# Gated short- and conformer-convolution layer with FFN for prompt and sample tokens

A Trainium2 kernel in Tile, and a series of changes to it. Each change is traced through the code, then its result is given.

The kernel keeps features on partitions and all 320 tokens on the free axis, and runs one layer as a sequence of units, each multiplying a block of weight columns into one or two PSUM banks. Weights arrive in `raw` tiles (five slots); ScalarE rounds them to `whi`, VectorE forms the remainder `wlo` (three slots each), and `prod` issues three matmuls per contraction chunk and bank. `run_group` interleaves the first three units while `x_chunk` transposes the input and `x_squares` sums its squares, so that the RMS factor `rb` can be applied after the matmuls. Each unit's `post` evacuates its banks, and the width-31 depthwise convolution and the layer norm run as background tasks through `pump`. Tracked tile dependencies order all data; `tc.issue_after` adds only placement within one engine's stream.

## The reference

~~~python
import jax, jax.numpy as jnp
from jax import lax
import numpy as np
D_MODEL = 2048
BATCH = 1
SEQ = 256
DEPTH = 1
DEC_BATCH = 8
DEC_SEQ = 8
PAST_LEN = 2048
PAGE_SIZE = 128
D_A = D_MODEL
D_B = D_MODEL
CONV_A_WIDTH = 3
CONV_B_WIDTH = 31
D_FF = ((8 * D_MODEL // 3 + 255) // 256) * 256
RMS_EPS = 1e-6
LN_EPS = 1e-5
IN_SPLITS = [D_A, 2 * D_A, 3 * D_A, 3 * D_A + D_B, 3 * D_A + 2 * D_B, 3 * D_A + 2 * D_B + D_MODEL]
N_IN = 3 * D_A + 2 * D_B + 2 * D_MODEL
kernel_name = "hybrid_shortconv_conformerconv_decode_step"
def _rmsnorm(x, g):
    xf = x.astype(jnp.float32)
    y = xf * lax.rsqrt(jnp.mean(xf * xf, axis=-1, keepdims=True) + RMS_EPS)
    return (y * g.astype(jnp.float32)).astype(x.dtype)
def _layernorm(x, g, b):
    xf = x.astype(jnp.float32)
    mu = jnp.mean(xf, axis=-1, keepdims=True)
    xc = xf - mu
    var = jnp.mean(xc * xc, axis=-1, keepdims=True)
    y = xc * lax.rsqrt(var + LN_EPS) * g.astype(jnp.float32) + b.astype(jnp.float32)
    return y.astype(x.dtype)
def _causal_depthwise(x, buf, w):
    width, ch = w.shape
    xp = jnp.concatenate([buf.astype(x.dtype), x], axis=1)
    y = lax.conv_general_dilated(
        xp, w.astype(x.dtype)[:, None, :], window_strides=(1,), padding='VALID',
        dimension_numbers=('NWC', 'WIO', 'NWC'), feature_group_count=ch)
    return y, xp[:, xp.shape[1] - (width - 1):]
def _layer(x, buf_a, buf_b, norm_mix_g, w_in, conv_a_w, w_out_a, conv_b_w, conv_b_bias,
           ln_b_g, ln_b_b, w_out_b, w_o, norm_ffn_g, w_gate, w_up, w_down):
    h = _rmsnorm(x, norm_mix_g)
    proj = jnp.einsum('btd,dn->btn', h, w_in)
    b_a, c_a, v_a, glu_a, glu_b, gate_a, gate_b = jnp.split(proj, IN_SPLITS, axis=-1)
    conv_a, new_a = _causal_depthwise(c_a * v_a, buf_a, conv_a_w)
    y_a = jnp.einsum('btc,cd->btd', b_a * conv_a, w_out_a)
    u = glu_a * jax.nn.sigmoid(glu_b)
    conv_b, new_b = _causal_depthwise(u, buf_b, conv_b_w)
    z = jax.nn.silu(_layernorm(conv_b + conv_b_bias, ln_b_g, ln_b_b))
    y_b = jnp.einsum('btc,cd->btd', z, w_out_b)
    merged = jax.nn.sigmoid(gate_a) * y_a + jax.nn.sigmoid(gate_b) * y_b
    x = x + jnp.einsum('btd,de->bte', merged, w_o)
    h2 = _rmsnorm(x, norm_ffn_g)
    ff = jax.nn.silu(jnp.einsum('btd,df->btf', h2, w_gate)) * jnp.einsum('btd,df->btf', h2, w_up)
    x = x + jnp.einsum('btf,fd->btd', ff, w_down)
    return x, new_a, new_b
def setup_inputs(seed: int = 0) -> dict:
    key = jax.random.key(seed)
    ks = jax.random.split(key, 20)
    f32 = jnp.float32
    nrm = lambda k, shape, scale: jax.random.normal(k, shape, f32) * scale
    return {
        "x_prompt": nrm(ks[0], (BATCH, SEQ, D_MODEL), 1.0),
        "x_sample": nrm(ks[1], (DEC_BATCH, DEC_SEQ, D_MODEL), 1.0),
        "state_conv_a": nrm(ks[2], (DEPTH, DEC_BATCH, CONV_A_WIDTH - 1, D_A), 0.5),
        "state_conv_b": nrm(ks[3], (DEPTH, DEC_BATCH, CONV_B_WIDTH - 1, D_B), 0.5),
        "norm_mix_g": 1.0 + nrm(ks[4], (DEPTH, D_MODEL), 0.02),
        "w_in": nrm(ks[5], (DEPTH, D_MODEL, N_IN), D_MODEL ** -0.5),
        "conv_a_w": nrm(ks[6], (DEPTH, CONV_A_WIDTH, D_A), CONV_A_WIDTH ** -0.5),
        "w_out_a": nrm(ks[7], (DEPTH, D_A, D_MODEL), D_A ** -0.5),
        "conv_b_w": nrm(ks[8], (DEPTH, CONV_B_WIDTH, D_B), CONV_B_WIDTH ** -0.5),
        "conv_b_bias": nrm(ks[9], (DEPTH, D_B), 0.02),
        "ln_b_g": 1.0 + nrm(ks[10], (DEPTH, D_B), 0.02),
        "ln_b_b": nrm(ks[11], (DEPTH, D_B), 0.02),
        "w_out_b": nrm(ks[12], (DEPTH, D_B, D_MODEL), D_B ** -0.5),
        "w_o": nrm(ks[13], (DEPTH, D_MODEL, D_MODEL), D_MODEL ** -0.5),
        "norm_ffn_g": 1.0 + nrm(ks[14], (DEPTH, D_MODEL), 0.02),
        "w_gate": nrm(ks[15], (DEPTH, D_MODEL, D_FF), D_MODEL ** -0.5),
        "w_up": nrm(ks[16], (DEPTH, D_MODEL, D_FF), D_MODEL ** -0.5),
        "w_down": nrm(ks[17], (DEPTH, D_FF, D_MODEL), D_FF ** -0.5),
        "final_norm_g": 1.0 + nrm(ks[18], (D_MODEL,), 0.02),
    }
def reference(x_prompt, x_sample, state_conv_a, state_conv_b, norm_mix_g, w_in, conv_a_w, w_out_a,
              conv_b_w, conv_b_bias, ln_b_g, ln_b_b, w_out_b, w_o, norm_ffn_g, w_gate, w_up, w_down,
              final_norm_g):
    xp, xs = x_prompt, x_sample
    pa, pb, sa, sb = [], [], [], []
    for l in range(DEPTH):
        params = (norm_mix_g[l], w_in[l], conv_a_w[l], w_out_a[l], conv_b_w[l], conv_b_bias[l],
                  ln_b_g[l], ln_b_b[l], w_out_b[l], w_o[l], norm_ffn_g[l], w_gate[l], w_up[l], w_down[l])
        zero_a = jnp.zeros((xp.shape[0], CONV_A_WIDTH - 1, D_A), xp.dtype)
        zero_b = jnp.zeros((xp.shape[0], CONV_B_WIDTH - 1, D_B), xp.dtype)
        xp, na, nb = _layer(xp, zero_a, zero_b, *params)
        pa.append(na)
        pb.append(nb)
        xs, ma, mb = _layer(xs, state_conv_a[l], state_conv_b[l], *params)
        sa.append(ma)
        sb.append(mb)
    y_prompt = _rmsnorm(xp, final_norm_g)
    y_sample = _rmsnorm(xs, final_norm_g)
    return (y_prompt, y_sample, jnp.stack(pa), jnp.stack(pb), jnp.stack(sa), jnp.stack(sb))
_drawn_inputs = setup_inputs
def setup_inputs(seed=0):
    import zlib
    import numpy as np
    out = dict(_drawn_inputs(seed))
    spreads = {}
    factors = {'conv_b_bias': 4.284,
     'ln_b_g': 7.909,
     'ln_b_b': 8.0,
     'norm_ffn_g': 4.273,
     'final_norm_g': 2.845}
    for name, (base, spread) in spreads.items():
        noise = np.random.default_rng([zlib.crc32(name.encode()), seed]).standard_normal(out[name].shape)
        drawn = base * np.exp(spread * noise) if base else spread * noise
        out[name] = __import__('jax').numpy.asarray(drawn.astype(out[name].dtype))
    for name, factor in factors.items():
        out[name] = (out[name] * factor).astype(out[name].dtype)
    return out
~~~

## The kernel

This version passes the check below.

~~~python
from contextlib import ExitStack
import concourse.bass as bass
import concourse.tile as tile
from concourse import mybir
from concourse.masks import make_identity
from concourse._compat import with_exitstack
F32 = mybir.dt.float32
F32R = mybir.dt.float32r
I32 = mybir.dt.int32
AF = mybir.ActivationFunctionType
ALU = mybir.AluOpType
PSUM = bass.MemoryType.PSUM
P = 128
D = 2048
NC = D // P
T = 320
TP = 256
SB, SS = 8, 8
TS = SB * SS
WA, WB = 3, 31
DFF = 5632
NF = DFF // P
RMS_EPS = 1e-6
LN_EPS = 1e-5
KP = 4
NB = 256
RAW_BUFS = 5
SPL_BUFS = 3
SLOTS = 100
DMA_AHEAD = 4
SPL_AHEAD = 2
@with_exitstack
def trunk_kernel(ctx: ExitStack, tc: tile.TileContext, a):
    nc = tc.nc
    ve, ac, te = nc.vector, nc.scalar, nc.tensor
    const = ctx.enter_context(tc.tile_pool(name="const", bufs=1))
    io = ctx.enter_context(tc.tile_pool(name="io", bufs=3))
    wp = ctx.enter_context(tc.tile_pool(name="wp", bufs=SPL_BUFS))
    cp = ctx.enter_context(tc.tile_pool(name="cp", bufs=SLOTS))
    sm = ctx.enter_context(tc.tile_pool(name="sm", bufs=1))
    ps_acc = ctx.enter_context(tc.tile_pool(name="ps_acc", bufs=6, space=PSUM))
    ps_t = ctx.enter_context(tc.tile_pool(name="ps_t", bufs=2, space=PSUM))
    uid = [0]
    def nm(s):
        uid[0] += 1
        return f"{s}_{uid[0]}"
    def slot(s, dt=F32, shape=(P, T)):
        return cp.tile(list(shape), dt, tag="c", name=nm(s))
    def iot(s, rows=P):
        return io.tile([rows, D], F32, tag="io", name=nm(s))
    def pst(s, shape=(P, 512)):
        return ps_t.tile(list(shape), F32, tag="t", name=nm(s))
    xv = [a["x_prompt"][0, 0:P], a["x_prompt"][0, P:TP], a["x_sample"].rearrange("b t d -> (b t) d")]
    blk = [(0, P), (P, P), (2 * P, TS)]
    HD = D // 2
    xt = [iot("xt") for _ in range(3)]
    def load_x(c0, c1, queues):
        hs = slice(c0 * P, c1 * P)
        for i, q in enumerate(queues):
            q.dma_start(out=xt[i][: blk[i][1], hs], in_=xv[i][:, hs])
    sp, aq = nc.sync, nc.scalar
    nc.gpsimd.memset(xt[2][TS:P, :], 0.0)
    grow = const.tile([NC, P], F32, name="grow")
    aq.dma_start(out=grow, in_=a["norm_mix_g"].rearrange("o (c p) -> (o c) p", p=P))
    load_x(0, 2, (sp, aq, aq))
    idle = slot("idle", F32R)
    ve.memset(idle.bitcast(F32), 0.0)
    o = pst("spin")
    for _ in range(10):
        first = te.matmul(o[:, :T], idle[:, 0:P], idle, start=True, stop=True, skip_group_check=True).ins
    ident = const.tile([P, P], F32, name="ident")
    make_identity(nc, ident)
    ones = const.tile([P, P], F32, name="ones")
    nc.gpsimd.memset(ones, 1.0)
    warm = const.tile([P, 1], F32, name="warm")
    ac.activation(out=warm, in_=ones[:, 0:1], func=AF.Sigmoid)
    gmix = const.tile([P, NC], F32, name="gmix")
    with tc.issue_after(first):
        pp = pst("pp")
        te.transpose(out=pp[:, 0:NC], in_=grow, identity=ident[:NC, :NC])
    gm = ve.tensor_copy(out=gmix, in_=pp[:, 0:NC]).ins
    prow = const.tile([P, 5, P], F32, name="prow")
    prm = const.tile([P, 5 * P], F32, name="prm")
    def load_params():
        r0 = 16
        for n, rows in (("norm_ffn_g", 16), ("conv_b_bias", 16), ("ln_b_g", 16), ("ln_b_b", 16)):
            nc.sync.dma_start(out=prow[r0 : r0 + rows, 0, :], in_=a[n].rearrange("o (c p) -> (o c) p", p=P))
            r0 += rows
        nc.sync.dma_start(out=prow[0:16, 0, :], in_=a["final_norm_g"].rearrange("(c p) -> c p", p=P))
        nc.sync.dma_start(out=prow[80:128, 0, :], in_=a["conv_a_w"].rearrange("o j (c p) -> (o j c) p", p=P))
        cbv = a["conv_b_w"].rearrange("o j (c p) -> (o j c) p", p=P)
        nc.sync.dma_start(out=prow[:, 1:4, :], in_=cbv[0:384].rearrange("(t q) p -> q t p", q=P))
        nc.sync.dma_start(out=prow[0:112, 4, :], in_=cbv[384:496])
    def turn_params():
        pp = pst("pp")
        for t in range(4):
            te.transpose(out=pp[:, t * P : (t + 1) * P], in_=prow[:, t, :], identity=ident)
        ve.tensor_copy(out=prm[:, 0:512], in_=pp)
        pp = pst("pp")
        te.transpose(out=pp[:, 0:112], in_=prow[0:112, 4, :], identity=ident[:112, :112])
        ve.tensor_copy(out=prm[:, 512:624], in_=pp[:, 0:112])
    def col(i):
        return prm[:, i : i + 1]
    g_mix = lambda c: gmix[:, c : c + 1]
    g_fin = lambda c: col(c)
    g_ffn = lambda c: col(16 + c)
    b_cb = lambda c: col(32 + c)
    g_ln = lambda c: col(48 + c)
    b_ln = lambda c: col(64 + c)
    w_ca = lambda j, c: col(80 + j * 16 + c)
    w_cb = lambda j, c: col(128 + j * 16 + c)
    pieces = []
    units = []
    def unit(w, n0, k0, nk, acts, post, nj=2):
        u = {"post": post, "acts": acts, "nk": nk, "nj": nj, "pieces": []}
        for k in range(0, nk, KP):
            q = {"w": w, "n0": n0, "k0": k0 + k, "ka": k, "n": min(KP, nk - k), "nb": nj * P}
            u["pieces"].append(len(pieces))
            pieces.append(q)
        units.append(u)
    def group(specs):
        us = []
        for w, n0, acts, post in specs:
            us.append({"post": post, "acts": acts, "nk": NC, "nj": 2, "pieces": []})
            units.append(us[-1])
        for k in range(0, NC, KP):
            for u, (w, n0, _, _) in zip(us, specs):
                u["pieces"].append(len(pieces))
                pieces.append({"w": w, "n0": n0, "k0": k, "ka": k, "n": KP, "nb": NB})
        return us
    nload = [0]
    after_load = {}
    last_load = [None]
    nsplit = [0]
    def load_to(i):
        while nload[0] <= min(i, len(pieces) - 1):
            q = pieces[nload[0]]
            n, nb = q["n"], q["nb"]
            r = wp.tile([P, KP, NB], F32, tag="raw", bufs=RAW_BUFS, name=nm("raw"))
            step = 2 if nload[0] == 0 else n
            for k in range(0, n, step):
                r0 = (q["k0"] + k) * P
                last_load[0] = nc.sync.dma_start(
                    out=r[:, k : k + step, :nb],
                    in_=q["w"][r0 : r0 + step * P, q["n0"] : q["n0"] + nb].rearrange("(k p) n -> p k n", p=P),
                )
                if (nload[0], k) in after_load:
                    after_load[nload[0], k]()
            q["raw"] = r
            nload[0] += 1
    def split_to(i):
        while nsplit[0] <= min(i, len(pieces) - 1):
            q = pieces[nsplit[0]]
            load_to(nsplit[0])
            n, nb = q["n"], q["nb"]
            h = wp.tile([P, KP, NB], F32R, tag="whi", name=nm("whi"))
            l = wp.tile([P, KP, NB], F32R, tag="wlo", name=nm("wlo"))
            q["hi"], q["lo"] = h, l
            if nsplit[0]:
                split(q, 0, n)
            nsplit[0] += 1
    def split(q, k0, k1):
        ks, nb = slice(k0, k1), q["nb"]
        ac.copy(out=q["hi"][:, ks, :nb], in_=q["raw"][:, ks, :nb])
        ve.tensor_tensor(
            out=q["lo"][:, ks, :nb], in0=q["raw"][:, ks, :nb], in1=q["hi"][:, ks, :nb].bitcast(F32), op=ALU.subtract
        )
    late = []
    def flush_late():
        for f in late:
            f()
        late.clear()
    bg = []
    credit = [0.0]
    def pump(us):
        credit[0] = min(credit[0], 0.0) + us
        while bg and credit[0] > 0:
            c, f = bg.pop(0)
            f()
            credit[0] -= c
    def drain():
        pump(1e9)
        credit[0] = 0.0
    def begin(u):
        acc = [ps_acc.tile([P, 512], F32, tag="acc", name=nm("acc")) for _ in range(u["nj"])]
        hi, lo = u["acts"]()
        nk = u["nk"]
        def prod(q, k, j):
            kk = q["ka"] + k
            wh = q["hi"][:, k, j * P : (j + 1) * P]
            wl = q["lo"][:, k, j * P : (j + 1) * P]
            o = acc[j][:, :T]
            te.matmul(o, wh, hi[kk], start=(kk == 0), stop=False)
            te.matmul(o, wh, lo[kk], start=False, stop=False)
            return te.matmul(o, wl, hi[kk], start=False, stop=(kk == nk - 1)).ins
        return acc, prod
    last_mm = [first]
    def run_group(us, at):
        on = [begin(u) for u in us]
        for r in range(NC // KP):
            for m, u in enumerate(us):
                pi = u["pieces"][r]
                load_to(pi + DMA_AHEAD)
                acc, prod = on[m]
                for k in range(KP):
                    at(r, m, k)
                    if k == 0:
                        with tc.issue_after(x_last["ac"]), tc.issue_after(x_last["ve"]):
                            split_to(pi + 1)
                    with tc.issue_after(last_mm[0]):
                        for j in range(2):
                            last = prod(pieces[pi], k, j)
                    last_mm[0] = last
                if r == NC // KP - 1:
                    u["post"](acc)
    def run(u, budget, pre=None, ahead=SPL_AHEAD):
        acc, prod = begin(u)
        for n, pi in enumerate(u["pieces"]):
            load_to(pi + DMA_AHEAD)
            if pre:
                pre(n)
            split_to(pi + ahead)
            q = pieces[pi]
            for k in range(q["n"]):
                for j in range(u["nj"]):
                    prod(q, k, j)
            if n == 0:
                flush_late()
            pump(budget)
        u["post"](acc)
    def hilo(val, s):
        h = slot(s + "h", F32R)
        l = slot(s + "l", F32R)
        ac.copy(out=h, in_=val)
        ve.tensor_tensor(out=l, in0=val, in1=h.bitcast(F32), op=ALU.subtract)
        return h, l
    def rsqrt(v, y, t, shape):
        s = tuple(slice(0, x) for x in shape)
        vv, yy, tt = v[s], y[s], t[s]
        ve.tensor_scalar(out=tt.bitcast(I32), in0=vv.bitcast(I32), scalar1=1, scalar2=None, op0=ALU.logical_shift_right)
        ve.tensor_scalar(
            out=yy.bitcast(I32), in0=tt.bitcast(I32), scalar1=-1.0, scalar2=float(0x5F3759DF), op0=ALU.mult, op1=ALU.add
        )
        for _ in range(3):
            ve.tensor_tensor(out=tt, in0=yy, in1=vv, op=ALU.mult)
            ve.scalar_tensor_tensor(out=tt, in0=tt, scalar=-0.5, in1=yy, op0=ALU.mult, op1=ALU.mult)
            ve.scalar_tensor_tensor(out=yy, in0=tt, scalar=1.5, in1=yy, op0=ALU.add, op1=ALU.mult)
    def csum(dst, src, c):
        if c == 0:
            ve.tensor_copy(out=dst, in_=src)
        else:
            ve.tensor_tensor(out=dst, in0=dst, in1=src, op=ALU.add)
    xs = tc.dram_tile([NC, P, T], F32, name="x_scratch")
    ss = sm.tile([P, 3], F32, name="ss")
    sq4 = sm.tile([P, 3, 4], F32, name="sq4")
    rst = sm.tile([P, 3], F32, name="rst")
    rtmp = sm.tile([P, 3], F32, name="rtmp")
    rb = sm.tile([P, T], F32, name="rb")
    xc = [None] * NC
    x_last = {}
    r_hi, r_lo = [None] * NC, [None] * NC
    h_hi, h_lo = [None] * NC, [None] * NC
    def x_chunk(c):
        px = pst("px")
        with tc.issue_after(last_mm[0]):
            for i, (t0, _) in enumerate(blk):
                last_mm[0] = te.transpose(
                    out=px[:, t0 : t0 + P], in_=xt[i][:, c * P : (c + 1) * P], identity=ident
                ).ins
        r_hi[c] = slot("rh", F32R)
        r_lo[c] = slot("rl", F32R)
        x_last["ac"] = ac.activation(out=r_hi[c], in_=px[:, :T], func=AF.Copy, scale=g_mix(c)).ins
        x_last["ve"] = ve.scalar_tensor_tensor(
            out=r_lo[c], in0=px[:, :T], scalar=g_mix(c), in1=r_hi[c].bitcast(F32), op0=ALU.mult, op1=ALU.subtract
        ).ins
        xc[c] = slot("xc")
        if c % 2:
            ve.tensor_copy(out=xc[c], in_=px[:, :T])
        else:
            ac.copy(out=xc[c], in_=px[:, :T])
    def x_squares(q):
        with tc.issue_after(x_last["ve"]), tc.issue_after(x_last["ac"]):
            for i in range(3):
                v = xt[i][:, q * 4 * P : (q + 1) * 4 * P]
                if i == 1:
                    ve.scalar_tensor_tensor(
                        out=v, in0=v, scalar=1.0, in1=v, op0=ALU.mult, op1=ALU.mult, accum_out=sq4[:, i, q : q + 1]
                    )
                else:
                    ac.activation(out=v, in_=v, func=AF.Square, accum_out=sq4[:, i, q : q + 1])
    def x_factor():
        ve.tensor_reduce(out=ss, in_=sq4, axis=mybir.AxisListType.X, op=ALU.add)
        ve.tensor_scalar(out=ss, in0=ss, scalar1=1.0 / D, scalar2=RMS_EPS, op0=ALU.mult, op1=ALU.add)
        rsqrt(ss, rst, rtmp, (P, 3))
        rps = pst("rps")
        for i, (t0, n) in enumerate(blk):
            dg = slot("dg", shape=(P, P))
            ve.tensor_scalar(out=dg[:n, :n], in0=ident[:n, :n], scalar1=rst[:n, i : i + 1], scalar2=None, op0=ALU.mult)
            te.matmul(rps[:, t0 : t0 + n], ones[:n, :], dg[:n, :n], start=(i == 0), stop=(i == 2), skip_group_check=True)
        ve.tensor_copy(out=rb, in_=rps[:, :T])
    def x_norm(c):
        nc.sync.dma_start(out=xs[c], in_=xc[c])
        hr = slot("hr")
        ve.scalar_tensor_tensor(out=hr, in0=xc[c], scalar=g_mix(c), in1=rb, op0=ALU.mult, op1=ALU.mult)
        h_hi[c], h_lo[c] = hilo(hr, "h")
    acts_r = lambda: (r_hi, r_lo)
    acts_h = lambda: (h_hi, h_lo)
    lnacc = sm.tile([P, T], F32, name="lnacc")
    stb = []
    def load_states(b):
        sbv = a["state_conv_b"].rearrange("o b j d -> (o b j) d")
        cs = slice(b * NB, (b + 1) * NB)
        if not stb:
            stb.extend(iot("stb", 120) for _ in range(2))
        for i in range(2):
            nc.sync.dma_start(out=stb[i][:, cs], in_=sbv[i * 120 : (i + 1) * 120, cs])
    def states_through():
        with tc.issue_after(last_load[0].ins):
            nc.sync.dma_start(out=a["new_b_s"][0, :, 0 : WB - 1 - SS, :], in_=a["state_conv_b"][0, :, SS : WB - 1, :])
    w_in = a["w_in"][0]
    O_B, O_C, O_V, O_GA, O_GB, O_SA, O_SB = (i * D for i in range(7))
    cb = [None] * NC
    sg = {}
    ex = [None] * NC
    def conv_b_tasks(c, up, st):
        tasks = []
        win = []
        def first():
            w = iot("win")[:, : (T // SS) * 40].rearrange("p (g k) -> p g k", k=40)
            win.append(w)
            nc.gpsimd.memset(w[:, 0:4, 0:32], 0.0)
            ub = up.rearrange("p (g t) -> p g t", t=SS)
            for i in range(5):
                g0 = 4 - i
                g1 = T // SS if i == 4 else TP // SS
                ac.copy(out=w[:, g0:g1, 8 * i : 8 * i + 8], in_=ub[:, 0 : g1 - g0, :])
            ac.copy(out=w[:, TP // SS :, 2:32], in_=st)
            cb[c] = slot("cb")
            ac.activation(out=cb[c], in_=up, func=AF.Identity, scale=w_cb(WB - 1, c), bias=b_cb(c))
        def tap(j):
            o = cb[c].rearrange("p (g t) -> p g t", t=SS)
            ve.scalar_tensor_tensor(out=o, in0=win[0][:, :, j + 2 : j + 10], scalar=w_cb(j, c), in1=o, op0=ALU.mult, op1=ALU.add)
        tasks.append((0.1, first))
        for j in range(WB - 2, -1, -1):
            tasks.append((0.42, lambda j=j: tap(j)))
        tasks.append((0.4, lambda: csum(lnacc, cb[c], c)))
        return tasks
    def post_gb(b, raw):
        def f(acc):
            if b == 0:
                load_states(0)
                load_states(1)
                turn_params()
            elif b < NC // 2 - 1:
                load_states(b + 1)
            if b == 3:
                load_state_a()
            for j in range(2):
                s = slot("sg")
                if raw:
                    ve.tensor_tensor(out=s, in0=acc[j][:, :T], in1=rb, op=ALU.mult)
                    ac.activation(out=s, in_=s, func=AF.Sigmoid)
                else:
                    ac.activation(out=s, in_=acc[j][:, :T], func=AF.Sigmoid)
                sg[2 * b + j] = s
        return f
    def turn_state_b(c):
        pt = pst("sT")
        for i in range(2):
            te.transpose(out=pt[:, i * 120 : (i + 1) * 120], in_=stb[i][:, c * P : (c + 1) * P], identity=ident[:120, :120])
        ex[c] = slot("ext", shape=(P, SB, WB - 1))
        ac.copy(out=ex[c], in_=pt[:, 0:240].rearrange("p (b j) -> p b j", b=SB))
    def post_ga(b, raw):
        def f(acc):
            uo = slot("uo", shape=(WB - 1 + TS, NB))
            for j in range(2):
                c = 2 * b + j
                turn_state_b(c)
                up = slot("up")
                ve.tensor_tensor(out=up, in0=acc[j][:, :T], in1=sg.pop(c), op=ALU.mult)
                if raw:
                    ve.tensor_tensor(out=up, in0=up, in1=rb, op=ALU.mult)
                pt = pst("uT")
                te.transpose(out=pt[: WB - 1 + TS, 0:P], in_=up[:, TP - (WB - 1) : T], identity=ident)
                ac.copy(out=uo[:, j * P : (j + 1) * P], in_=pt[: WB - 1 + TS, 0:P])
                bg.extend(conv_b_tasks(c, up, ex[c]))
            cs = slice(b * NB, (b + 1) * NB)
            nc.sync.dma_start(out=a["new_b_p"][0, 0, :, cs], in_=uo[: WB - 1])
            nc.sync.dma_start(out=a["new_b_s"][0, :, WB - 1 - SS : WB - 1, cs], in_=uo[WB - 1 :])
        return f
    csb = {}
    cva = {}
    sta = {}
    sar = []
    cvg = [None]
    a_hi, a_lo = [None] * NC, [None] * NC
    SR = SB * (WA - 1)
    VG = 7
    def load_state_a():
        for h in range(2):
            rows = slot("sar", shape=(P, P))
            for c in range(NC // 2):
                nc.sync.dma_start(
                    out=rows[c * SR : (c + 1) * SR, :],
                    in_=a["state_conv_a"].rearrange("o b j d -> (o b j) d")[:, (h * NC // 2 + c) * P : (h * NC // 2 + c + 1) * P],
                )
            sar.append(rows)
    def turn_state_a():
        t = slot("sta", shape=(P, NC * SR))
        pt = pst("aT")
        for h in range(2):
            te.transpose(out=pt[:, h * P : (h + 1) * P], in_=sar[h], identity=ident)
        ac.copy(out=t, in_=pt[:, 0 : NC * SR])
        sta[0] = t
    def rows_a(c0, n):
        w = 2 * (SB + 1)
        pt = pst("vT")
        te.transpose(out=pt[: w * n, 0:P], in_=cvg[0], identity=ident)
        vo = slot("vo", shape=(w * VG, P))
        ac.copy(out=vo[: w * n, :], in_=pt[: w * n, 0:P])
        cs = slice(c0 * P, (c0 + n) * P)
        nc.sync.dma_start(out=a["new_a_p"][0, 0, :, cs].rearrange("j (c p) -> j c p", p=P), in_=vo[: 2 * n])
        nc.sync.dma_start(
            out=a["new_a_s"][0, :, :, cs].rearrange("b j (c p) -> (b j) c p", p=P), in_=vo[2 * n : w * n]
        )
    def post_c(b):
        def f(acc):
            if b == 0:
                turn_state_a()
            for j in range(2):
                s = slot("cs")
                ac.copy(out=s, in_=acc[j][:, :T])
                csb[2 * b + j] = s
        return f
    def post_v(b):
        def f(acc):
            for j in range(2):
                c = 2 * b + j
                cvp = slot("cvp")
                cve = slot("cve", shape=(P, SB, WA - 1 + SS))
                ac.copy(out=cve[:, :, 0 : WA - 1], in_=sta[0][:, c * SR : (c + 1) * SR].rearrange("p (b j) -> p b j", b=SB))
                ve.tensor_tensor(out=cvp, in0=acc[j][:, :T], in1=csb.pop(c), op=ALU.mult)
                ac.copy(out=cve[:, :, WA - 1 :], in_=cvp[:, TP:T].rearrange("p (b t) -> p b t", b=SB))
                g, cg = c - c % VG, c % VG
                ng = min(VG, NC - g)
                if cg == 0:
                    cvg[0] = slot("cvl", shape=(P, 2 * (SB + 1) * ng))
                ac.copy(
                    out=cvg[0].rearrange("p (i t c) -> p i t c", t=2, c=ng)[:, :, :, cg],
                    in_=cvp[:, TP - SS : T].rearrange("p (i t) -> p i t", t=SS)[:, :, SS - 2 :],
                )
                if cg == ng - 1:
                    rows_a(g, ng)
                o = slot("ca")
                os_ = o[:, TP:T].rearrange("p (b t) -> p b t", b=SB)
                ac.activation(out=o, in_=cvp, func=AF.Copy, scale=w_ca(2, c))
                for t in (1, 0):
                    s_ = WA - 1 - t
                    oo = o[:, s_:TP]
                    ve.scalar_tensor_tensor(out=oo, in0=cvp[:, 0 : TP - s_], scalar=w_ca(t, c), in1=oo, op0=ALU.mult, op1=ALU.add)
                    ve.scalar_tensor_tensor(out=os_, in0=cve[:, :, t : t + SS], scalar=w_ca(t, c), in1=os_, op0=ALU.mult, op1=ALU.add)
                cva[c] = o
        return f
    def post_b(b):
        def f(acc):
            for j in range(2):
                c = 2 * b + j
                v = slot("av")
                ve.tensor_tensor(out=v, in0=acc[j][:, :T], in1=cva.pop(c), op=ALU.mult)
                a_hi[c], a_lo[c] = hilo(v, "a")
        return f
    mu = rb
    lnv = sm.tile([P, T], F32, name="lnv")
    lnr = sm.tile([P, T], F32, name="lnr")
    lnt = sm.tile([P, T], F32, name="lnt")
    z_hi, z_lo = [None] * NC, [None] * NC
    def ln_tasks():
        tasks = []
        def mean():
            p = pst("mu")
            te.matmul(p[:, :T], ones, lnacc, start=True, stop=True)
            ve.tensor_scalar(out=mu, in0=p[:, :T], scalar1=1.0 / D, scalar2=None, op0=ALU.mult)
        tasks.append((0.5, mean))
        def center(c):
            ve.tensor_tensor(out=cb[c], in0=cb[c], in1=mu, op=ALU.subtract)
            q = slot("sq")
            ac.activation(out=q, in_=cb[c], func=AF.Square)
            csum(lnacc, q, c)
        for c in range(NC):
            tasks.append((0.8, lambda c=c: center(c)))
        def var():
            p = pst("var")
            te.matmul(p[:, :T], ones, lnacc, start=True, stop=True)
            ve.tensor_scalar(out=lnv, in0=p[:, :T], scalar1=1.0 / D, scalar2=LN_EPS, op0=ALU.mult, op1=ALU.add)
            rsqrt(lnv, lnr, lnt, (P, T))
        tasks.append((5.0, var))
        def norm(c):
            z = cb[c]
            ve.tensor_tensor(out=z, in0=z, in1=lnr, op=ALU.mult)
            s = slot("sz")
            ac.activation(out=s, in_=z, func=AF.Sigmoid, scale=g_ln(c), bias=b_ln(c))
            ve.tensor_scalar(out=z, in0=z, scalar1=g_ln(c), scalar2=b_ln(c), op0=ALU.mult, op1=ALU.add)
            ve.tensor_tensor(out=z, in0=z, in1=s, op=ALU.mult)
        for c in range(NC):
            tasks.append((1.1, lambda c=c: norm(c)))
        return tasks
    def zsplit(c):
        z_hi[c], z_lo[c] = hilo(cb[c], "z")
    gts = {}
    m_a = [None] * NC
    m_hi, m_lo = [None] * NC, [None] * NC
    def post_gate(b):
        def f(acc):
            for j in range(2):
                s = slot("gt")
                ac.activation(out=s, in_=acc[j][:, :T], func=AF.Sigmoid)
                gts[2 * b + j] = s
        return f
    def post_ya(b):
        def f(acc):
            for j in range(2):
                c = 2 * b + j
                m_a[c] = slot("ma")
                ve.tensor_tensor(out=m_a[c], in0=acc[j][:, :T], in1=gts.pop(c), op=ALU.mult)
        return f
    def post_yb(b):
        def f(acc):
            for j in range(2):
                c = 2 * b + j
                t = slot("mt")
                ve.tensor_tensor(out=t, in0=acc[j][:, :T], in1=gts.pop(c), op=ALU.mult)
                ve.tensor_tensor(out=t, in0=t, in1=m_a[c], op=ALU.add)
                m_hi[c], m_lo[c] = hilo(t, "m")
        return f
    x2 = [None] * NC
    g_hi, g_lo = [None] * NC, [None] * NC
    facc, rf = lnacc, lnr
    def post_o(b):
        def f(acc):
            for j in range(2):
                c = 2 * b + j
                xr = slot("xr")
                nc.sync.dma_start(out=xr, in_=xs[c])
                x2[c] = slot("x2")
                ve.tensor_tensor(out=x2[c], in0=acc[j][:, :T], in1=xr, op=ALU.add)
                h = slot("gh", F32R)
                l = slot("gl", F32R)
                ac.activation(out=h, in_=x2[c], func=AF.Copy, scale=g_ffn(c))
                ve.scalar_tensor_tensor(out=l, in0=x2[c], scalar=g_ffn(c), in1=h.bitcast(F32), op0=ALU.mult, op1=ALU.subtract)
                g_hi[c], g_lo[c] = h, l
                q = slot("sq")
                ac.activation(out=q, in_=x2[c], func=AF.Square)
                csum(facc, q, c)
        return f
    def ffn_stat():
        p = pst("fv")
        te.matmul(p[:, :T], ones, facc, start=True, stop=True)
        ve.tensor_scalar(out=lnv, in0=p[:, :T], scalar1=1.0 / D, scalar2=RMS_EPS, op0=ALU.mult, op1=ALU.add)
        rsqrt(lnv, rf, lnt, (P, T))
    f_hi, f_lo = [None] * NF, [None] * NF
    fp = {}
    def post_g(f0):
        def f(acc):
            for j in range(2):
                t = slot("ft")
                s = slot("fs")
                ve.tensor_tensor(out=t, in0=acc[j][:, :T], in1=rf, op=ALU.mult)
                ac.activation(out=s, in_=t, func=AF.Sigmoid)
                ve.tensor_tensor(out=t, in0=t, in1=s, op=ALU.mult)
                ve.tensor_tensor(out=t, in0=t, in1=rf, op=ALU.mult)
                fp[f0 + j] = t
        return f
    def post_u(f0):
        def f(acc):
            for j in range(2):
                t = fp.pop(f0 + j)
                ve.tensor_tensor(out=t, in0=acc[j][:, :T], in1=t, op=ALU.mult)
                f_hi[f0 + j], f_lo[f0 + j] = hilo(t, "f")
        return f
    def post_d1(b):
        def f(acc):
            for j in range(2):
                c = 2 * b + j
                ve.tensor_tensor(out=x2[c], in0=acc[j][:, :T], in1=x2[c], op=ALU.add)
        return f
    yt = []
    pv = []
    pv_last = [None]
    ya_last = [None]
    outs = [a["y_prompt"][0, 0:P], a["y_prompt"][0, P:TP], a["y_sample"].rearrange("b t d -> (b t) d")]
    def tok_sum(src, first, last):
        for i, (t0, n) in enumerate(blk):
            pv_last[0] = te.matmul(pv[0][:n, i : i + 1], src[:, t0 : t0 + n], ones[:, 0:1], start=(first and i == 0), stop=last, skip_group_check=True).ins
    def last_chunk(acc, c):
        x3 = x2[c]
        ve.tensor_tensor(out=x3, in0=acc[:, :T], in1=x3, op=ALU.add)
        xg = slot("xg")
        q = slot("sq")
        ac.activation(out=q, in_=x3, func=AF.Square)
        ve.tensor_scalar(out=xg, in0=x3, scalar1=g_fin(c), scalar2=None, op0=ALU.mult)
        return xg, q
    def post_d2(c0, n):
        def f(acc):
            if not yt:
                yt.extend(iot("yt") for _ in range(3))
            for j in range(n):
                c = c0 + j
                xg, q = last_chunk(acc[j], c)
                fin = c == NC - 1
                if fin:
                    pv.append(pst("pv"))
                    tok_sum(facc, True, False)
                    tok_sum(q, False, True)
                else:
                    csum(facc, q, c)
                if c == 0:
                    ac.activation(out=warm, in_=facc[:, 0:1], func=AF.Sqrt)
                if fin:
                    with tc.issue_after(pv_last[0]):
                        pa = to_rows(xg)
                    finish(pa)
                    spin()
                else:
                    late.append(lambda c=c, xg=xg: rows_out(c, xg))
        return f
    def to_rows(xg):
        pa = pst("ya")
        for i, (t0, n) in enumerate(blk):
            ya_last[0] = te.transpose(out=pa[:n, i * P : (i + 1) * P], in_=xg[:, t0 : t0 + n], identity=ident).ins
        return pa
    def rows_out(c, xg):
        pa = to_rows(xg)
        cs = slice(c * P, (c + 1) * P)
        ac.copy(out=yt[0][:, cs], in_=pa[:, 0:P])
        ac.copy(out=yt[1][:, cs], in_=pa[:, P : 2 * P])
        ac.copy(out=yt[2][:TS, cs], in_=pa[:TS, 2 * P : 3 * P])
    def spin():
        z = slot("idle", F32R)
        nc.gpsimd.memset(z.bitcast(F32), 0.0)
        zb = z.bitcast(mybir.dt.bfloat16)
        with tc.issue_after(ya_last[0]):
            o = pst("spin")
            for w, v, n in (
                (z, z, T), (z, z[:, 0:1].to_broadcast([P, T]), T), (z, z[:, 1 : 1 + NB], NB), (z, z, NB), (zb, zb, T), (zb, zb, 512),
            ):
                for _ in range(6):
                    te.matmul(o[:, :n], w[:, 0:P], v[:, 0:n], start=True, stop=True, skip_group_check=True)
    def finish(pa):
        p = pv[0]
        ve.tensor_scalar(out=ss[:, 0:2], in0=p[:, 0:2], scalar1=1.0 / D, scalar2=RMS_EPS, op0=ALU.mult, op1=ALU.add)
        ve.tensor_scalar(out=ss[:TS, 2:3], in0=p[:TS, 2:3], scalar1=1.0 / D, scalar2=RMS_EPS, op0=ALU.mult, op1=ALU.add)
        ac.activation(out=rtmp, in_=ss, func=AF.Sqrt)
        ve.reciprocal(out=rst, in_=rtmp)
        ve.tensor_tensor(out=rtmp, in0=rst, in1=rst, op=ALU.mult)
        ve.tensor_tensor(out=rtmp, in0=rtmp, in1=ss, op=ALU.mult)
        ve.tensor_scalar(out=rtmp, in0=rtmp, scalar1=-0.5, scalar2=1.5, op0=ALU.mult, op1=ALU.add)
        ve.tensor_tensor(out=rst, in0=rst, in1=rtmp, op=ALU.mult)
        for i, (_, n) in enumerate(blk):
            r = rst[:n, i : i + 1]
            for h in range(2):
                lo_, hi_ = h * HD, h * HD + HD - h * P
                md = lo_ + 640
                ve.tensor_scalar(out=yt[i][:n, lo_:md], in0=yt[i][:n, lo_:md], scalar1=r, scalar2=None, op0=ALU.mult)
                ac.activation(out=yt[i][:n, md:hi_], in_=yt[i][:n, md:hi_], func=AF.Copy, scale=r)
                if h:
                    ve.tensor_scalar(out=yt[i][:n, hi_:D], in0=pa[:n, i * P : (i + 1) * P], scalar1=r, scalar2=None, op0=ALU.mult)
                nc.sync.dma_start(out=outs[i][:, h * HD : (h + 1) * HD], in_=yt[i][:n, h * HD : (h + 1) * HD])
    wg, wu, wd = a["w_gate"][0], a["w_up"][0], a["w_down"][0]
    seq = []
    def add(w, n0, k0, nk, acts, post, budget, nj=2, **kw):
        unit(w, n0, k0, nk, acts, post, nj)
        seq.append((len(units) - 1, budget, kw))
    def mark(f):
        seq.append((f, 0, None))
    def at_start(r, m, k):
        if r == 0 and m == 0:
            if k == 0:
                x_chunk(0)
                split_to(0)
                x_chunk(1)
                with tc.issue_after(gm):
                    split(pieces[0], 0, 2)
            elif k == 1:
                x_chunk(2)
                split(pieces[0], 2, 4)
            elif k == 2:
                x_chunk(3)
        elif m == 2 and r < 3:
            x_chunk(4 * r + 4 + k)
        elif m == 0 and k == 1:
            x_squares(r - 1)
        elif m == 0 and r == 3 and k == 2:
            x_squares(3)
            x_factor()
    def pre_h(base, of):
        def f(n):
            for c in range((base + n) * NC // of, (base + n + 1) * NC // of):
                x_norm(c)
        return f
    BG1, BG2, BG3 = 1.3, 1.3, 1.1
    first_units = group([
        (w_in, O_GB, acts_r, post_gb(0, True)),
        (w_in, O_GA, acts_r, post_ga(0, True)),
        (w_in, O_GB + NB, acts_r, post_gb(1, True)),
    ])
    add(w_in, O_GA + NB, 0, NC, acts_r, post_ga(1, True), 0.9, pre=pre_h(0, 12))
    add(w_in, O_GB + 2 * NB, 0, NC, acts_r, post_gb(2, True), 0.9, pre=pre_h(4, 12))
    add(w_in, O_GA + 2 * NB, 0, NC, acts_r, post_ga(2, True), 0.9, pre=pre_h(8, 12))
    for b in range(3, NC // 2):
        add(w_in, O_GB + b * NB, 0, NC, acts_h, post_gb(b, False), BG1)
        add(w_in, O_GA + b * NB, 0, NC, acts_h, post_ga(b, False), BG1)
    mark(states_through)
    for b in range(NC // 2):
        add(w_in, O_C + b * NB, 0, NC, acts_h, post_c(b), BG2)
        add(w_in, O_V + b * NB, 0, NC, acts_h, post_v(b), BG2)
        add(w_in, O_B + b * NB, 0, NC, acts_h, post_b(b), BG2)
    mark(lambda: bg.extend(ln_tasks()))
    for b in range(NC // 2):
        add(w_in, O_SA + b * NB, 0, NC, acts_h, post_gate(b), BG3)
        add(a["w_out_a"][0], b * NB, 0, NC, lambda: (a_hi, a_lo), post_ya(b), BG3)
    mark(lambda: bg.extend((0.8, lambda c=c: zsplit(c)) for c in range(NC)))
    for b in range(NC // 2):
        add(w_in, O_SB + b * NB, 0, NC, acts_h, post_gate(b), BG3)
    mark(drain)
    for b in range(NC // 2):
        add(a["w_out_b"][0], b * NB, 0, NC, lambda: (z_hi, z_lo), post_yb(b), 0)
    for b in range(NC // 2):
        add(a["w_o"][0], b * NB, 0, NC, lambda: (m_hi, m_lo), post_o(b), 0)
    mark(ffn_stat)
    HF = NF // 2
    for half in range(2):
        for b in range(HF // 2):
            f0 = half * HF + 2 * b
            add(wg, f0 * P, 0, NC, lambda: (g_hi, g_lo), post_g(f0), 0)
            add(wu, f0 * P, 0, NC, lambda: (g_hi, g_lo), post_u(f0), 0)
        acts = lambda half=half: (f_hi[half * HF : (half + 1) * HF], f_lo[half * HF : (half + 1) * HF])
        if half == 0:
            for b in range(NC // 2):
                add(wd, b * NB, 0, HF, acts, post_d1(b), 0)
        else:
            for b in range(NC // 2 - 1):
                add(wd, b * NB, HF, HF, acts, post_d2(2 * b, 2), 0)
            for c in (NC - 2, NC - 1):
                add(wd, c * P, HF, HF, acts, post_d2(c, 1), 0, nj=1)
    sps = (sp, sp, sp)
    after_load[0, 0] = lambda: load_x(2, 4, sps)
    after_load[2, 0] = lambda: load_x(4, 8, sps)
    after_load[3, 0] = load_params
    after_load[5, 0] = lambda: load_x(8, 12, sps)
    after_load[8, 0] = lambda: load_x(12, 16, sps)
    run_group(first_units, at_start)
    for what, budget, kw in seq:
        if callable(what):
            what()
        else:
            run(units[what], budget, **kw)
_INS = [
    "x_prompt", "x_sample", "state_conv_a", "state_conv_b", "norm_mix_g", "w_in", "conv_a_w", "w_out_a",
    "conv_b_w", "conv_b_bias", "ln_b_g", "ln_b_b", "w_out_b", "w_o", "norm_ffn_g", "w_gate", "w_up", "w_down",
    "final_norm_g",
]
_OUTS = [
    ("y_prompt", (1, TP, D)),
    ("y_sample", (SB, SS, D)),
    ("new_a_p", (1, 1, WA - 1, D)),
    ("new_b_p", (1, 1, WB - 1, D)),
    ("new_a_s", (1, SB, WA - 1, D)),
    ("new_b_s", (1, SB, WB - 1, D)),
]
def kernel(**inputs):
    import numpy as _np
    import concourse.bacc as _bacc
    import concourse.tile as _tile
    from concourse import mybir as _mybir
    from concourse.bass_utils import run_bass_kernel_spmd as _run
    nc = _bacc.Bacc("TRN2", target_bir_lowering=False, num_devices=1)
    arrays, args = {}, {}
    for name in _INS:
        x = _np.ascontiguousarray(inputs[name])
        arrays[f"in_{name}"] = x
        args[name] = nc.dram_tensor(f"in_{name}", x.shape, _mybir.dt.from_np(x.dtype), kind="ExternalInput").ap()
    for name, shape in _OUTS:
        args[name] = nc.dram_tensor(f"out_{name}", shape, F32, kind="ExternalOutput").ap()
    with _tile.TileContext(nc, schedule_with_timeline_sim=True) as tc:
        trunk_kernel(tc, args)
    r = _run(nc, [arrays], core_ids=[0])
    return tuple(r.results[0][f"out_{name}"] for name, _ in _OUTS)
~~~

## The check

Each version is built for the chip and then run in the instruction-level simulator with its race detector on. The run must end, and the outputs must be finite and agree with the reference within bounds. A version can fail by a data race (a PSUM bank conflict among them), a semaphore race, a deadlock, NaN or inf, wrong values, a read of memory that it has not written, or a refusal by the build. The simulator fills memory that was never written with NaN and refuses most reads of bytes that still belong to an earlier tile. Tile gives a tile its slot at its first write; tiles of one tag take their slots in the order in which the code first writes them, while other ready work may be reordered; a deadlock over slots is found when the kernel is built.

## Change 1, to the kernel above

~~~diff
--- before.py
+++ after.py
@@ -204,7 +204,7 @@
                 acc, prod = on[m]
                 for k in range(KP):
                     at(r, m, k)
-                    if k == 0:
+                    if k == (2 if pi == 0 else 0):
                         with tc.issue_after(x_last["ac"]), tc.issue_after(x_last["ve"]):
                             split_to(pi + 1)
                     with tc.issue_after(last_mm[0]):
@@ -299,7 +299,8 @@
             te.matmul(rps[:, t0 : t0 + n], ones[:n, :], dg[:n, :n], start=(i == 0), stop=(i == 2), skip_group_check=True)
         ve.tensor_copy(out=rb, in_=rps[:, :T])
     def x_norm(c):
-        nc.sync.dma_start(out=xs[c], in_=xc[c])
+        with tc.issue_after(last_load[0].ins):
+            nc.sync.dma_start(out=xs[c], in_=xc[c])
         hr = slot("hr")
         ve.scalar_tensor_tensor(out=hr, in0=xc[c], scalar=g_mix(c), in1=rb, op0=ALU.mult, op1=ALU.mult)
         h_hi[c], h_lo[c] = hilo(hr, "h")
~~~

The change moves the first `split_to(pi + 1)` call of `run_group` from `k == 0` to `k == 2` and orders each store to `xs` after the latest weight load. Two things are to be checked: whether the `whi` and `wlo` tiles of piece 1 are written before `prod` reads them, and whether the load in `last_load[0]` can issue without waiting on anything behind the `xs` store.

`group` interleaves three units, so `pi` is 3r + m and piece 0 belongs to `r == 0`, `m == 0`. There `split_to(0)` only allocates piece 0's `whi` and `wlo`; `split(pieces[0], 0, 2)` and `split(pieces[0], 2, 4)` fill them at `k == 0` and `k == 1`. At `k == 2`, `split_to(pi + 1)` traces piece 1's `ac.copy` and `ve.tensor_tensor` behind chunk 3's `x_last` instructions. The matmuls of piece 1 are first traced at `m == 1`, so their read dependencies put them behind both writes, with two of three slots in use.

In `run`, `load_to(pi + DMA_AHEAD)` precedes `pre(n)`, so `last_load[0]` is the load of piece pi + 4: piece 16 when `pi` is 12. With five `raw` slots it takes that of piece 11, whose two readers were traced at `pi` 10. Their `whi` and `wlo` slots come from piece 8, released by matmuls traced earlier still. The store waits for `xc[c]` and is placed behind that load in the sync engine's stream, and nothing the load needs lies behind the store, so no circle forms.

Verdict: it passes the check.

Result: the version passed the check.

## Change 2, to the kernel above

~~~diff
--- before.py
+++ after.py
@@ -60,9 +60,9 @@
             q.dma_start(out=xt[i][: blk[i][1], hs], in_=xv[i][:, hs])
     sp, aq = nc.sync, nc.scalar
     nc.gpsimd.memset(xt[2][TS:P, :], 0.0)
+    load_x(0, 2, (sp, aq, aq))
     grow = const.tile([NC, P], F32, name="grow")
     aq.dma_start(out=grow, in_=a["norm_mix_g"].rearrange("o (c p) -> (o c) p", p=P))
-    load_x(0, 2, (sp, aq, aq))
     idle = slot("idle", F32R)
     ve.memset(idle.bitcast(F32), 0.0)
     o = pst("spin")
@@ -78,7 +78,7 @@
     with tc.issue_after(first):
         pp = pst("pp")
         te.transpose(out=pp[:, 0:NC], in_=grow, identity=ident[:NC, :NC])
-    gm = ve.tensor_copy(out=gmix, in_=pp[:, 0:NC]).ins
+    ve.tensor_copy(out=gmix, in_=pp[:, 0:NC])
     prow = const.tile([P, 5, P], F32, name="prow")
     prm = const.tile([P, 5 * P], F32, name="prm")
     def load_params():
@@ -192,9 +192,8 @@
             o = acc[j][:, :T]
             te.matmul(o, wh, hi[kk], start=(kk == 0), stop=False)
             te.matmul(o, wh, lo[kk], start=False, stop=False)
-            return te.matmul(o, wl, hi[kk], start=False, stop=(kk == nk - 1)).ins
+            te.matmul(o, wl, hi[kk], start=False, stop=(kk == nk - 1))
         return acc, prod
-    last_mm = [first]
     def run_group(us, at):
         on = [begin(u) for u in us]
         for r in range(NC // KP):
@@ -205,12 +204,9 @@
                 for k in range(KP):
                     at(r, m, k)
                     if k == 0:
-                        with tc.issue_after(x_last["ac"]), tc.issue_after(x_last["ve"]):
-                            split_to(pi + 1)
-                    with tc.issue_after(last_mm[0]):
-                        for j in range(2):
-                            last = prod(pieces[pi], k, j)
-                    last_mm[0] = last
+                        split_to(pi + 1)
+                    for j in range(2):
+                        prod(pieces[pi], k, j)
                 if r == NC // KP - 1:
                     u["post"](acc)
     def run(u, budget, pre=None, ahead=SPL_AHEAD):
@@ -262,22 +258,20 @@
     h_hi, h_lo = [None] * NC, [None] * NC
     def x_chunk(c):
         px = pst("px")
-        with tc.issue_after(last_mm[0]):
+        with tc.issue_after(first):
             for i, (t0, _) in enumerate(blk):
-                last_mm[0] = te.transpose(
-                    out=px[:, t0 : t0 + P], in_=xt[i][:, c * P : (c + 1) * P], identity=ident
-                ).ins
+                te.transpose(out=px[:, t0 : t0 + P], in_=xt[i][:, c * P : (c + 1) * P], identity=ident)
         r_hi[c] = slot("rh", F32R)
         r_lo[c] = slot("rl", F32R)
-        x_last["ac"] = ac.activation(out=r_hi[c], in_=px[:, :T], func=AF.Copy, scale=g_mix(c)).ins
-        x_last["ve"] = ve.scalar_tensor_tensor(
+        ac.activation(out=r_hi[c], in_=px[:, :T], func=AF.Copy, scale=g_mix(c))
+        ve.scalar_tensor_tensor(
             out=r_lo[c], in0=px[:, :T], scalar=g_mix(c), in1=r_hi[c].bitcast(F32), op0=ALU.mult, op1=ALU.subtract
-        ).ins
+        )
         xc[c] = slot("xc")
         if c % 2:
-            ve.tensor_copy(out=xc[c], in_=px[:, :T])
+            x_last["ve"] = ve.tensor_copy(out=xc[c], in_=px[:, :T]).ins
         else:
-            ac.copy(out=xc[c], in_=px[:, :T])
+            x_last["ac"] = ac.copy(out=xc[c], in_=px[:, :T]).ins
     def x_squares(q):
         with tc.issue_after(x_last["ve"]), tc.issue_after(x_last["ac"]):
             for i in range(3):
@@ -586,7 +580,6 @@
     yt = []
     pv = []
     pv_last = [None]
-    ya_last = [None]
     outs = [a["y_prompt"][0, 0:P], a["y_prompt"][0, P:TP], a["y_sample"].rearrange("b t d -> (b t) d")]
     def tok_sum(src, first, last):
         for i, (t0, n) in enumerate(blk):
@@ -619,14 +612,13 @@
                     with tc.issue_after(pv_last[0]):
                         pa = to_rows(xg)
                     finish(pa)
-                    spin()
                 else:
                     late.append(lambda c=c, xg=xg: rows_out(c, xg))
         return f
     def to_rows(xg):
         pa = pst("ya")
         for i, (t0, n) in enumerate(blk):
-            ya_last[0] = te.transpose(out=pa[:n, i * P : (i + 1) * P], in_=xg[:, t0 : t0 + n], identity=ident).ins
+            te.transpose(out=pa[:n, i * P : (i + 1) * P], in_=xg[:, t0 : t0 + n], identity=ident)
         return pa
     def rows_out(c, xg):
         pa = to_rows(xg)
@@ -634,17 +626,6 @@
         ac.copy(out=yt[0][:, cs], in_=pa[:, 0:P])
         ac.copy(out=yt[1][:, cs], in_=pa[:, P : 2 * P])
         ac.copy(out=yt[2][:TS, cs], in_=pa[:TS, 2 * P : 3 * P])
-    def spin():
-        z = slot("idle", F32R)
-        nc.gpsimd.memset(z.bitcast(F32), 0.0)
-        zb = z.bitcast(mybir.dt.bfloat16)
-        with tc.issue_after(ya_last[0]):
-            o = pst("spin")
-            for w, v, n in (
-                (z, z, T), (z, z[:, 0:1].to_broadcast([P, T]), T), (z, z[:, 1 : 1 + NB], NB), (z, z, NB), (zb, zb, T), (zb, zb, 512),
-            ):
-                for _ in range(6):
-                    te.matmul(o[:, :n], w[:, 0:P], v[:, 0:n], start=True, stop=True, skip_group_check=True)
     def finish(pa):
         p = pv[0]
         ve.tensor_scalar(out=ss[:, 0:2], in0=p[:, 0:2], scalar1=1.0 / D, scalar2=RMS_EPS, op0=ALU.mult, op1=ALU.add)
@@ -677,19 +658,18 @@
             if k == 0:
                 x_chunk(0)
                 split_to(0)
+                split(pieces[0], 0, 2)
                 x_chunk(1)
-                with tc.issue_after(gm):
-                    split(pieces[0], 0, 2)
             elif k == 1:
                 x_chunk(2)
                 split(pieces[0], 2, 4)
             elif k == 2:
                 x_chunk(3)
-        elif m == 2 and r < 3:
-            x_chunk(4 * r + 4 + k)
+        elif m and r < 3 and k % 2 == 0:
+            x_chunk(4 * r + 4 + 2 * (m - 1) + k // 2)
         elif m == 0 and k == 1:
             x_squares(r - 1)
-        elif m == 0 and r == 3 and k == 2:
+        if r == 3 and m == 0 and k == 0:
             x_squares(3)
             x_factor()
     def pre_h(base, of):
~~~

The change removes several ordering edges and the closing `spin`, reorders the early loads and splits, spreads the `x_chunk` calls differently, and moves `x_squares(3)` and `x_factor` to `k == 0`. Two things are to be checked: whether each `xt` block has been transposed by `x_chunk` before `x_squares` overwrites it, and whether all four columns of `sq4` are written before `x_factor` reduces them.

Chunks 0 to 3 are transposed at `r == 0`, `m == 0`. The index `4 * r + 4 + 2 * (m - 1) + k // 2` yields chunks 4 to 7 in round 0, 8 to 11 in round 1 and 12 to 15 in round 2. `x_squares(q)` overwrites the columns of chunks 4q to 4q + 3, for q = 0 and 1 in rounds 1 and 2, and for q = 2 and 3 in round 3. Every block's transposes are traced before its squares, and the write-after-read dependency holds the overwrite back.

`sq4` has shape `[P, 3, 4]`, and `x_squares(q)` writes column q for the three blocks. In round 3, `if r == 3 and m == 0 and k == 0:` calls `x_squares(3)` and then `x_factor()`. The call `x_squares(r - 1)` that writes column 2 comes at `k == 1`.

So `ve.tensor_reduce(out=ss, in_=sq4, axis=mybir.AxisListType.X, op=ALU.add)` is traced when columns 0, 1 and 3 hold nine of twelve sums. The write of column 2 must follow that read, and the reduction takes three unwritten words in each partition.

Verdict: it reads memory that it has not written, or goes out of bounds.

Result: the version read memory that it had not written, or went out of bounds.

~~~text
RuntimeError: Attempt to read data for sbuf tensor sq4_117 (id: 18) accessed memory that's partially uninitialized
~~~

## Change 3, to the kernel above

~~~diff
--- before.py
+++ after.py
@@ -205,12 +205,9 @@
                 for k in range(KP):
                     at(r, m, k)
                     if k == 0:
-                        with tc.issue_after(x_last["ac"]), tc.issue_after(x_last["ve"]):
-                            split_to(pi + 1)
-                    with tc.issue_after(last_mm[0]):
-                        for j in range(2):
-                            last = prod(pieces[pi], k, j)
-                    last_mm[0] = last
+                        split_to(pi + 1)
+                    for j in range(2):
+                        prod(pieces[pi], k, j)
                 if r == NC // KP - 1:
                     u["post"](acc)
     def run(u, budget, pre=None, ahead=SPL_AHEAD):
~~~

The change removes from `run_group` the edges that placed `split_to` after `x_last` and `prod` after `last_mm[0]`, together with the update of `last_mm[0]`. Two things are to be checked: whether the matmuls into each `acc` bank still begin with the one that has `start=True`, and whether the `raw`, `whi` and `wlo` slots can always be released to the next piece.

`begin` gives each unit two `acc` tiles of `[P, 512]` F32, 2 KiB a partition, so the group's six tiles occupy six banks. Into one tile `prod` traces 48 matmuls, three for each `kk` from 0 to 15, and `start=(kk == 0)` is true only on the first. All 48 write the same `acc[j][:, :T]`, so write-after-write dependencies keep the traced order without `last_mm[0]`. The Trainium skill (PSUM — Partial Sum Buffer) states that the first-flag matmul clears bits across its whole bank; that bank holds only this tile, so no other sum is disturbed.

At piece `pi`, `load_to(pi + DMA_AHEAD)` needs the `raw` slot of piece pi - 1, whose readers were traced at pi - 2, or inside `at_start` for piece 0. `split_to(pi + 1)` needs the `whi` and `wlo` slots of piece pi - 2, whose last readers are matmuls already traced two pieces back. Each release therefore rests on earlier code, and deleting issue edges adds no wait to that chain.

Verdict: it passes the check.

Result: the version passed the check.

## Change 4, on top of change 3

~~~diff
--- before.py
+++ after.py
@@ -60,9 +60,9 @@
             q.dma_start(out=xt[i][: blk[i][1], hs], in_=xv[i][:, hs])
     sp, aq = nc.sync, nc.scalar
     nc.gpsimd.memset(xt[2][TS:P, :], 0.0)
+    load_x(0, 2, (sp, aq, aq))
     grow = const.tile([NC, P], F32, name="grow")
     aq.dma_start(out=grow, in_=a["norm_mix_g"].rearrange("o (c p) -> (o c) p", p=P))
-    load_x(0, 2, (sp, aq, aq))
     idle = slot("idle", F32R)
     ve.memset(idle.bitcast(F32), 0.0)
     o = pst("spin")
@@ -78,7 +78,7 @@
     with tc.issue_after(first):
         pp = pst("pp")
         te.transpose(out=pp[:, 0:NC], in_=grow, identity=ident[:NC, :NC])
-    gm = ve.tensor_copy(out=gmix, in_=pp[:, 0:NC]).ins
+    ve.tensor_copy(out=gmix, in_=pp[:, 0:NC])
     prow = const.tile([P, 5, P], F32, name="prow")
     prm = const.tile([P, 5 * P], F32, name="prm")
     def load_params():
@@ -259,22 +259,20 @@
     h_hi, h_lo = [None] * NC, [None] * NC
     def x_chunk(c):
         px = pst("px")
-        with tc.issue_after(last_mm[0]):
+        with tc.issue_after(first):
             for i, (t0, _) in enumerate(blk):
-                last_mm[0] = te.transpose(
-                    out=px[:, t0 : t0 + P], in_=xt[i][:, c * P : (c + 1) * P], identity=ident
-                ).ins
+                te.transpose(out=px[:, t0 : t0 + P], in_=xt[i][:, c * P : (c + 1) * P], identity=ident)
         r_hi[c] = slot("rh", F32R)
         r_lo[c] = slot("rl", F32R)
-        x_last["ac"] = ac.activation(out=r_hi[c], in_=px[:, :T], func=AF.Copy, scale=g_mix(c)).ins
-        x_last["ve"] = ve.scalar_tensor_tensor(
+        ac.activation(out=r_hi[c], in_=px[:, :T], func=AF.Copy, scale=g_mix(c))
+        ve.scalar_tensor_tensor(
             out=r_lo[c], in0=px[:, :T], scalar=g_mix(c), in1=r_hi[c].bitcast(F32), op0=ALU.mult, op1=ALU.subtract
-        ).ins
+        )
         xc[c] = slot("xc")
         if c % 2:
-            ve.tensor_copy(out=xc[c], in_=px[:, :T])
+            x_last["ve"] = ve.tensor_copy(out=xc[c], in_=px[:, :T]).ins
         else:
-            ac.copy(out=xc[c], in_=px[:, :T])
+            x_last["ac"] = ac.copy(out=xc[c], in_=px[:, :T]).ins
     def x_squares(q):
         with tc.issue_after(x_last["ve"]), tc.issue_after(x_last["ac"]):
             for i in range(3):
@@ -583,7 +581,6 @@
     yt = []
     pv = []
     pv_last = [None]
-    ya_last = [None]
     outs = [a["y_prompt"][0, 0:P], a["y_prompt"][0, P:TP], a["y_sample"].rearrange("b t d -> (b t) d")]
     def tok_sum(src, first, last):
         for i, (t0, n) in enumerate(blk):
@@ -616,14 +613,13 @@
                     with tc.issue_after(pv_last[0]):
                         pa = to_rows(xg)
                     finish(pa)
-                    spin()
                 else:
                     late.append(lambda c=c, xg=xg: rows_out(c, xg))
         return f
     def to_rows(xg):
         pa = pst("ya")
         for i, (t0, n) in enumerate(blk):
-            ya_last[0] = te.transpose(out=pa[:n, i * P : (i + 1) * P], in_=xg[:, t0 : t0 + n], identity=ident).ins
+            te.transpose(out=pa[:n, i * P : (i + 1) * P], in_=xg[:, t0 : t0 + n], identity=ident)
         return pa
     def rows_out(c, xg):
         pa = to_rows(xg)
@@ -631,17 +627,6 @@
         ac.copy(out=yt[0][:, cs], in_=pa[:, 0:P])
         ac.copy(out=yt[1][:, cs], in_=pa[:, P : 2 * P])
         ac.copy(out=yt[2][:TS, cs], in_=pa[:TS, 2 * P : 3 * P])
-    def spin():
-        z = slot("idle", F32R)
-        nc.gpsimd.memset(z.bitcast(F32), 0.0)
-        zb = z.bitcast(mybir.dt.bfloat16)
-        with tc.issue_after(ya_last[0]):
-            o = pst("spin")
-            for w, v, n in (
-                (z, z, T), (z, z[:, 0:1].to_broadcast([P, T]), T), (z, z[:, 1 : 1 + NB], NB), (z, z, NB), (zb, zb, T), (zb, zb, 512),
-            ):
-                for _ in range(6):
-                    te.matmul(o[:, :n], w[:, 0:P], v[:, 0:n], start=True, stop=True, skip_group_check=True)
     def finish(pa):
         p = pv[0]
         ve.tensor_scalar(out=ss[:, 0:2], in0=p[:, 0:2], scalar1=1.0 / D, scalar2=RMS_EPS, op0=ALU.mult, op1=ALU.add)
@@ -674,16 +659,15 @@
             if k == 0:
                 x_chunk(0)
                 split_to(0)
+                split(pieces[0], 0, 2)
                 x_chunk(1)
-                with tc.issue_after(gm):
-                    split(pieces[0], 0, 2)
             elif k == 1:
                 x_chunk(2)
                 split(pieces[0], 2, 4)
             elif k == 2:
                 x_chunk(3)
-        elif m == 2 and r < 3:
-            x_chunk(4 * r + 4 + k)
+        elif m and r < 3 and k % 2 == 0:
+            x_chunk(4 * r + 4 + 2 * (m - 1) + k // 2)
         elif m == 0 and k == 1:
             x_squares(r - 1)
         elif m == 0 and r == 3 and k == 2:
~~~

The change ties `x_chunk` transposes to `first`, reorders early loads and splits, sets `x_last` from the `xc` copies, spreads the chunks over two units, and removes `spin`. Two things are to be checked: whether every chunk's `r_hi` and `r_lo` are written before `prod` reads them, and whether `x_squares` overwrites an `xt` block only after its transposes have read it.

Round 0 of the first unit traces chunks 0 and 1 at `k == 0`, chunk 2 at `k == 1` and chunk 3 at `k == 2`, while `prod` reads chunk `k` at step `k`. For `m` of 1 and 2 with even `k`, `4 * r + 4 + 2 * (m - 1) + k // 2` gives 4 to 7, 8 to 11 and 12 to 15 in rounds 0, 1 and 2. Each later round r reads chunks 4r to 4r + 3, all traced one round before. `begin` holds the list objects `r_hi` and `r_lo`, so `prod` finds the new tiles, and read dependencies order it behind their writes.

`x_squares` takes q = 0, 1, 2 at `k == 1` of rounds 1, 2, 3 and q = 3 at `k == 2` of round 3. Their blocks were transposed in rounds 0, 0, 1 and 2, so the write-after-read dependency on `xt` holds each overwrite behind those reads. Chunks 0 and 1 have set both keys of `x_last` before the first call. `x_factor` follows q = 3, when all four columns of `sq4` are written.

Verdict: it passes the check.

Result: the version passed the check.
